# A change to a kernel

A Trainium2 kernel in Tile. Each change is traced through the code before it is run; then its result is given, and at the end why.

## The inputs

From the reference program:

~~~python
D_MODEL = 1024
BATCH = 1
SEQ = 512
DEPTH = 1
CHUNK = 64
Q_BLOCK = 128
EPS = 1e-6
D_FF = 2816
N_MOD = 9
GDN_HEADS = 4
GDN_DK = 128
GDN_DV = 128
CONV_K = 4
MLA_HEADS = 4
MLA_NOPE = 128
MLA_ROPE = 64
MLA_V = 128
MLA_Q_LORA = 384
MLA_KV_LORA = 256
ROPE_BASE = 10000.0
GDN_WIDTH = GDN_HEADS * GDN_DV
MLA_WIDTH = MLA_HEADS * MLA_V
MIX_WIDTH = GDN_WIDTH + MLA_WIDTH
IN_SPLITS = (GDN_HEADS * GDN_DK,
             GDN_HEADS * GDN_DK,
             GDN_WIDTH,
             GDN_WIDTH,
             GDN_HEADS,
             GDN_HEADS,
             MLA_Q_LORA,
             MLA_KV_LORA,
             MLA_ROPE)
N_IN = sum(IN_SPLITS)
IN_OFFSETS = tuple(int(o) for o in np.cumsum(IN_SPLITS)[:-1])
kernel_name = "hybrid_gdn_mla_macaron_adaln_block"
~~~

The reference program's inputs, by name, type and shape:

~~~text
x: float32 [1, 512, 1024]
c: float32 [1, 1024]
positions: int32 [1, 512]
w_ada: float32 [1, 1024, 9216]
b_ada: float32 [1, 9216]
ffn1_w_in: float32 [1, 1024, 5632]
ffn1_w_out: float32 [1, 2816, 1024]
w_in: float32 [1, 1024, 2760]
gdn_conv_w: float32 [1, 4, 1536]
gdn_a_log: float32 [1, 4]
gdn_dt_bias: float32 [1, 4]
gdn_norm_w: float32 [1, 128]
mla_q_norm_w: float32 [1, 384]
mla_w_uq: float32 [1, 384, 768]
mla_kv_norm_w: float32 [1, 256]
mla_w_ukv: float32 [1, 256, 1024]
qkn_q_nope: float32 [1, 128]
qkn_q_rope: float32 [1, 64]
qkn_k_nope: float32 [1, 128]
qkn_k_rope: float32 [1, 64]
mla_out_norm_w: float32 [1, 128]
w_out: float32 [1, 1024, 1024]
ffn2_w_in: float32 [1, 1024, 5632]
ffn2_w_out: float32 [1, 2816, 1024]
~~~

## The kernel

This version passes the check below. Parts that the changes do not touch are left out, as marked.

~~~python
import math
from contextlib import contextmanager
import numpy as np
import concourse.bass as bass
import concourse.tile as tile
from concourse import mybir
from concourse.masks import make_identity
from concourse._compat import with_exitstack
F32 = mybir.dt.float32
F32R = mybir.dt.float32r
I32 = mybir.dt.int32
AF = mybir.ActivationFunctionType
ALU = mybir.AluOpType
AX = mybir.AxisListType
P = 128
NT = 512
D = 1024
KT = D // P
NB = NT // P
DFF = 2816
FT = DFF // P
# ... lines 22 to 27 stand in the diff
        for g in list(gens):
            if next(g, "end") == "end":
                gens.remove(g)
class Side:
    def __init__(self, wide=1):
        self.todo, self.open, self.wide, self.at = [], [], wide, 0
    def add(self, *gens):
        self.todo.extend(gens)
    def step(self, n=1):
        for _ in range(n):
            while len(self.open) < self.wide and self.todo:
                self.open.append(self.todo.pop(0))
            if not self.open:
                return
            self.at %= len(self.open)
            if next(self.open[self.at], "end") == "end":
                self.open.pop(self.at)
            else:
                self.at += 1
# ... lines 47 to 49 left out
class Rates:
    def __init__(self, sides, rates):
        self.sides, self.rates, self.at = sides, rates, 0
    def step(self, n=1):
        self.at += n
        for side, r in zip(self.sides, self.rates):
            side.step(int(self.at * r + .01) - int((self.at - n) * r + .01))
class Block:
    def __init__(self, ctx, tc, ins, out):
        self.ctx, self.tc, self.nc, self.ins, self.out = ctx, tc, tc.nc, ins, out
        self.cp = ctx.enter_context(tc.tile_pool(name="cp", bufs=1))
        self.sp = ctx.enter_context(tc.tile_pool(name="sp", bufs=4))
        self.wp = ctx.enter_context(tc.tile_pool(name="wp", bufs=4))
        self.slots = ctx.enter_context(tc.tile_pool(name="slots", bufs=56))
        self.late = None
        self.psa = ctx.enter_context(tc.tile_pool(name="psa", bufs=3, space=bass.MemoryType.PSUM))
        self.psb = ctx.enter_context(tc.tile_pool(name="psb", bufs=5, space=bass.MemoryType.PSUM))
        self.n = 0
        self.mod = {}
        self.specs, self.ready = [], []
        self.tabled = None
    def name(self, s):
        self.n += 1
        return f"{s}{self.n}"
    def slot(self, dt=F32, s="s", late=False):
        pool = self.slots if not (late and self.late) else self.late
        return pool.tile([P, NT], dt, tag="slot", name=self.name(s))
    def const(self, shape, dt=F32, s="c"):
        n = self.name(s)
        return self.cp.tile(shape, dt, tag=n, name=n)
    def small(self, w, s="m", bufs=4):
        return self.sp.tile([P, w], F32, tag=f"{s}{w}", name=self.name(s), bufs=bufs)
    def acc(self):
        return self.psa.tile([P, NT], F32, tag="a", name=self.name("pa"))
    def aux(self):
        return self.psb.tile([P, NT], F32, tag="b", name=self.name("pb"))
    def load(self, dst, src):
        return self.nc.sync.dma_start(dst, src)
    @contextmanager
    def traced(self):
        every = self.nc.cur_bb.bb.instructions
        last, found = every[-1], []
        yield found
        found += every[next(k for k in reversed(range(len(every))) if every[k] is last) + 1:]
    def follow(self, ins, name):
        self.tc.add_manual_dep(ins, name, mybir.DependencyInfo(
            mybir.DependencyClass.NoSync, mybir.DependencyReason.DATA), reason="issue order")
    @contextmanager
    def in_order(self):
        with self.traced() as block:
            yield
        self.ends = {}
        for i in block:
            if i.engine in self.ends:
                self.follow(i, self.ends[i.engine])
            self.ends[i.engine] = i.name
    @contextmanager
    def matmuls_in_order(self, after=None):
# ... lines 108 to 117 left out
    def behind(self):
        ends = self.ends
# ... lines 120 to 124 left out
    def table(self, *args, **kw):
        ins = self.nc.scalar.activation(*args, **kw).ins
        if self.tabled:
            self.follow(ins, self.tabled)
        self.tabled = ins.name
    def rsqrt(self, v, n, y=None, t=None):
        nc = self.nc
        y = self.small(n, "ry", bufs=6) if y is None else y
# ... lines 133 to 140 left out
        for _ in range(3):
# ... lines 142 to 145 left out
    def split_w(self, raw, hi, lo):
        self.nc.scalar.copy(hi, raw)
        self.nc.vector.tensor_tensor(out=lo, in0=raw, in1=hi.bitcast(F32), op=ALU.subtract)
    def w_tiles(self):
        t = lambda dt, tag: self.wp.tile([P, 8, P], dt, tag=tag, name=self.name(tag))
        return t(F32, "wr"), t(F32R, "wh"), t(F32R, "wl")
    def unit(self, src, kts=8):
        raw, hi, lo = self.w_tiles()
        self.load(raw[:, :kts, :], src.rearrange("(k p) f -> p k f", p=P))
        self.split_w(raw[:, :kts, :], hi[:, :kts, :], lo[:, :kts, :])
        return hi, lo
    def unit_wide(self, src):
        raw, hi, lo = self.w_tiles()
        self.load(raw.rearrange("p (k e) f -> p k (e f)", k=4), src.rearrange("(k p) f -> p k f", p=P))
        self.split_w(raw, hi, lo)
        half = lambda w, e: w.rearrange("p (k e) f -> p k e f", k=4)[:, :, e, :]
        return [(half(hi, e), half(lo, e)) for e in range(2)]
    def unit_krab(self):
        w = self.ins["w_in"][0]
        raw, hi, lo = self.w_tiles()
        self.nc.gpsimd.memset(raw[:, :, 72:], 0.0)
        self.load(raw[:, :, 0:64], w[:, 2696:2760].rearrange("(k p) f -> p k f", p=P))
        self.load(raw[:, :, 64:72], w[:, 2048:2056].rearrange("(k p) f -> p k f", p=P))
        self.split_w(raw, hi, lo)
        return hi, lo
# ... lines 171 to 184 stand in the diff
        self.specs.append(self.unit_krab)
        for c0 in (512, 0, 1024, 1536):
            for h in range(4):
                cols(w, c0 + h * P)
# ... lines 189 to 195 stand in the diff
    def next_unit(self, ahead=1):
        self.prefetch(1 + ahead)
        return self.ready.pop(0)
    def mm3(self, out, wh, wl, xh, xl, start, stop):
        mm = self.nc.tensor.matmul
        mm(out, wh, xh, start=start, stop=False)
        mm(out, wh, xl, start=False, stop=False)
        mm(out, wl, xh, start=False, stop=stop)
    def dense(self, p, unit, xs, ts=slice(0, NT), k0=0, k1=KT, last=KT - 1, off=0):
        hi, lo = unit
        for k in range(k0, k1):
            xh, xl = xs[k + off]
            self.mm3(p[:, ts], hi[:, k, :], lo[:, k, :], xh[:, ts], xl[:, ts], k + off == 0, k + off == last)
    def setup(self):
        nc, ins = self.nc, self.ins
        self.vecs = self.slot(s="vecs")[:, :P]
        self.load(self.vecs[72:80, :], ins["c"].rearrange("o (t p) -> (o t) p", p=P))
        self.load(self.vecs[0:72, :], ins["b_ada"].rearrange("o (t p) -> (o t) p", p=P))
        xd = ins["x"][0]
        self.xtok = [[self.slot(s="xt") for _ in range(2)] for _ in range(NB)]
        for b in range(NB):
            for j in range(2):
                self.load(self.xtok[b][j], xd[b * P:(b + 1) * P, j * NT:(j + 1) * NT])
        self.ident = self.const([P, P], s="ident")
        make_identity(nc, self.ident)
        self.ones = self.const([P, P], s="ones")
        nc.gpsimd.memset(self.ones, 1.0)
        self.mhalf = self.const([P, 16], s="mhalf")
        nc.gpsimd.memset(self.mhalf, -0.5)
        nc.scalar.activation(self.small(1, "warm"), self.ones[:, 0:1], AF.Silu)
    def phase0(self):
        nc = self.nc
        xall = self.const([P, KT, NT], s="xT")
        self.xT = [xall[:, t, :] for t in range(KT)]
        ss = self.const([P, 2 * NB], s="ss")
# ... lines 231 to 233 left out
        self.sc = self.const([P, 8], s="sc")
        nc.scalar.activation(self.sc, pv[:, 72:80], AF.Silu)
        self.vT = self.const([P, 72], s="vT")
        nc.vector.tensor_copy(self.vT, pv[:, :72])
        self.sel4 = self.const([P, 1], s="sel4")
# ... lines 239 to 244 left out
        tiles = [(b, j) for b in range(NB) for j in range(2)]
# ... lines 246 to 263 left out
        def weights(kt):
            raw, hi, lo = loads[kt][1]
# ... lines 266 to 282 left out
        hh, hl = self.h[0]
        nc.scalar.activation(hh, t, AF.Identity, scale=self.c2[:, 0:1], bias=self.c1[:, 0:1])
# ... lines 285 to 289 left out
        for kt in range(KT):
            (hi, lo), (xh, xl) = w, self.h[kt]
            more = kt + 1 < KT
            if kt + 2 < KT:
                loads.append(self.phase0_load(kt + 2))
            if kt == 0:
                for j in range(6):
                    nc.tensor.matmul(pu[j], hi[:, j, :], xh, start=True, stop=False)
                rb = self.spread_diag(dg, NB)
            for j in range(6):
# ... lines 300 to 303 left out
                if j == 2 and more:
                    columns(kt + 1, *cols)
                    self.modulate([kt + 1], slice(0, NT), rb, self.c2, self.c1)
                    if kt == 0:
                        w = weights(kt + 1)
                if kt > 0:
                    self.mm3(pu[j], hi[:, j, :], lo[:, j, :], xh, xl, False, kt == KT - 1)
                else:
                    nc.tensor.matmul(pu[j], hi[:, j, :], xl, start=False, stop=False)
                    nc.tensor.matmul(pu[j], lo[:, j, :], xh, start=False, stop=False)
        return pu
    def phase0_load(self, kt):
        a1, win = self.ins["w_ada"][0], self.ins["ffn1_w_in"][0]
        a = self.p0.tile([P, KT, 2, P], F32, tag="ar", name=self.name("ar"))
        w = self.w_tiles()
        def ada():
            for m in range(2):
                self.load(a[:, :, m, :], a1[:, m * D + kt * P:m * D + (kt + 1) * P].rearrange("(k p) n -> p k n", p=P))
        ada()
        self.loaded = self.load(w[0][:, :6, :].rearrange("p (m j) f -> p m (j f)", m=2),
                  win[kt * P:(kt + 1) * P, :].rearrange("p (m f) -> p m f", m=2)[:, :, :384])
        return a, w
    def phase0_cols(self, kt, a):
        nc = self.nc
        pg = self.aux()
        for q in range(4):
            for e in range(2):
                kc = 2 * q + e
                nc.tensor.matmul(pg[32 * q:32 * q + 32, :256], self.sc[:, kc:kc + 1].to_broadcast([P, 32]),
                                 a[:, kc], start=(e == 0), stop=(e == 1), tile_position=(0, 32 * q))
        sg = self.slot(s="sg")[:, :256]
        nc.scalar.copy(sg, pg[:, :256])
# ... lines 336 to 341 stand in the diff
        nc = self.nc
        n = r.shape[1]
        dg = self.slot(s="dg")
        for i in range(n):
            nc.vector.tensor_scalar(out=dg[:, i * P:(i + 1) * P], in0=self.ident, scalar1=r[:, i:i + 1], scalar2=None,
                                    op0=ALU.mult)
        return dg
    def spread_diag(self, dg, n):
# ... lines 350 to 352 left out
        rb = self.slot(s="rb")
        nc.scalar.copy(rb[:, :n * P], pr[:, :n * P])
        return rb
    def modulate(self, kts, ts, rb, scale, shift):
        nc = self.nc
        w = ts.stop - ts.start
        def low(kt, t):
            hh, hl = self.h[kt]
            nc.vector.scalar_tensor_tensor(out=hl[:, ts], in0=t[:, :w], scalar=shift[:, kt:kt + 1],
                                           in1=hh[:, ts].bitcast(F32), op0=ALU.add, op1=ALU.subtract)
        last = None
        for kt in kts:
            t = self.slot(s="hm")
            nc.vector.scalar_tensor_tensor(out=t[:, :w], in0=self.xT[kt][:, ts], scalar=scale[:, kt:kt + 1], in1=rb[:, :w],
                                           op0=ALU.mult, op1=ALU.mult)
            nc.scalar.activation(self.h[kt][0][:, ts], t[:, :w], AF.Identity, bias=shift[:, kt:kt + 1])
            if last:
                low(*last)
            last = (kt, t)
        low(*last)
    def square_in(self, t, ts, acc):
        nc = self.nc
        w = ts.stop - ts.start
        if t == 0:
            nc.scalar.activation(acc[:, ts], self.xT[t][:, ts], AF.Square)
            return
        sq = self.slot(s="sq")
# ... lines 380 to 394 stand in the diff
        with self.matmuls_in_order(self.last_mm):
# ... lines 396 to 402 stand in the diff
                    drain(nb)
                    self.prefetch(1)
        return ps
    def colsum(self, sq):
        nc = self.nc
        n = sq.shape[1] // P
        pc = self.aux()
# ... lines 410 to 417 left out
    def ada_rest(self, groups, late=False):
        nc = self.nc
        a1 = self.ins["w_ada"][0]
        waiting = None
        def pair(kc, o):
            src = a1[kc * P:(kc + 2) * P, o:o + NT]
            if late:
                a = [self.slot(s="ar") for _ in range(2)]
                for e in range(2):
                    self.load(a[e], src[e * P:(e + 1) * P])
                return a
            a = self.early.tile([P, 2, NT], F32, tag="ar", name=self.name("ar"), bufs=3)
            self.load(a, src.rearrange("(k p) n -> p k n", p=P))
            return [a[:, e] for e in range(2)]
        for g in groups:
            accs = []
            for c in range(4 * g, min(4 * g + 4, 14)):
                acc = self.slot(s="aa") if late else self.early.tile([P, NT], F32, tag="aa", name=self.name("aa"), bufs=6)
                for kc in range(0, KT, 2):
                    for e, a in enumerate(pair(kc, 2 * D + c * NT)):
                        sc = self.sc[:, kc + e:kc + e + 1]
                        if kc + e == 0:
                            nc.vector.tensor_scalar(out=acc, in0=a, scalar1=sc, scalar2=None, op0=ALU.mult)
                        else:
                            nc.vector.scalar_tensor_tensor(out=acc, in0=a, scalar=sc, in1=acc, op0=ALU.mult, op1=ALU.add)
                    yield
                    if waiting and kc in (2, 4):
                        if next(waiting, "end") == "end":
                            waiting = None
                accs.append(acc)
            waiting = self.ada_columns(g, accs)
        yield
        yield
        for _ in waiting:
            yield
            yield
    def ada_columns(self, g, accs):
# ... lines 455 to 467 left out
        src = pt.rearrange("p (s q) -> p s q", s=4)[:, :, 0:32 * n:32]
        bias = self.vT[:, 16 + 16 * g:16 + 16 * g + 4 * n].rearrange("p (q s) -> p s q", s=4)
        nc.vector.tensor_tensor(out=col.rearrange("p (q s) -> p s q", s=4), in0=src, in1=bias, op=ALU.add)
        for h in range(n // 2):
            j = 2 + 2 * g + h
            part = col[:, 8 * h:8 * h + 8]
# ... lines 474 to 478 left out
    def glu(self, pg, pu, late=False):
        nc = self.nc
        s = self.slot(s="sg")
        nc.scalar.activation(s, pg, AF.Silu)
        a = self.slot(s="af")
        nc.vector.tensor_tensor(out=a, in0=s, in1=pu, op=ALU.mult)
        ah, al = self.slot(F32R, "ah", late), self.slot(F32R, "al", late)
        nc.scalar.copy(ah, a)
        nc.vector.tensor_tensor(out=al, in0=a, in1=ah.bitcast(F32), op=ALU.subtract)
        return ah, al
    def proj(self, p=None):
        u = self.next_unit()
        p = p or self.acc()
        self.dense(p, u, self.h)
        return p
    def late_enter(self, n):
        self.late_pool = self.tc.tile_pool(name="late", bufs=n)
        self.late = self.late_pool.__enter__()
    def late_exit(self):
        self.late_pool.__exit__(None, None, None)
        self.late = None
    def ffn1(self):
        with self.tc.tile_pool(name="p0", bufs=3) as self.p0:
            with self.in_order():
                pu = self.phase0()
        self.late_pool = self.tc.tile_pool(name="early", bufs=4)
        self.early = self.late_pool.__enter__()
        with self.behind():
            act = [self.glu(pu[f], pu[3 + f]) for f in range(3)]
        side, consts = Side(), Side()
        side.add(self.ada_rest((0, 1)))
        consts.add(self.mixer_consts())
        def units(f0, f1):
            for f in range(f0, f1):
                ps = []
                for _ in range(2):
                    u, p = self.next_unit(), self.acc()
                    for k in (0, 4):
                        self.dense(p, u, self.h, k0=k, k1=k + 4)
                    side.step()
                    ps.append(p)
                side.step(1)
                consts.step()
                act.append(self.glu(*ps, f >= 17))
        with self.behind():
            units(3, 6)
        units(6, 17)
        side.flush()
        self.late_exit()
# ... lines 528 to 542 stand in the diff
                u = units[i] if units else self.next_unit()
                if fine:
                    self.dense(p, u, act, ts, 0, 4, FT - 1, k0)
                    yield
# ... lines 547 to 575 stand in the diff
            drain(parts(last + 1, ha, units))
            self.new_h()
            na = self.norm_half(0, accum, norm)
            for i, _ in enumerate(parts(last + 1, hb, units, True)):
                if i in (1, 3, 4):
                    next(na, None)
                if i % 2:
                    self.prefetch(i // 2 + 1)
            for i, _ in enumerate(parts(last, hb)):
                drain(na)
                self.prefetch(3)
        return self.norm_half(1, accum, norm)
    def store(self, t, blocks):
        nc = self.nc
        b0, n = blocks[0], len(blocks)
        p = self.aux()
        for i, b in enumerate(blocks):
            nc.tensor.transpose(p[:, i * P:(i + 1) * P], self.xT[t][:, b * P:(b + 1) * P], self.ident)
        o = self.slot(s="o")
        nc.scalar.copy(o[:, :n * P], p[:, :n * P])
# ... lines 596 to 609 stand in the diff
        nc, ins = self.nc, self.ins
        cw = self.slot(s="cw")[:57, :P]
        pos_i = self.slot(I32, s="posi")[:NB, :P]
        vb = self.const([P, 136], s="vb")
        with self.tc.issue_after(self.loaded.ins):
            self.load(cw[:48, :], ins["gdn_conv_w"][0].rearrange("j (t p) -> (j t) p", p=P))
            self.load(pos_i, ins["positions"].rearrange("o (b p) -> (o b) p", p=P))
            row = 48
            self.vcol = {}
            for name, n in (("mla_q_norm_w", 3), ("mla_kv_norm_w", 2), ("gdn_norm_w", 1), ("qkn_q_nope", 1),
                            ("qkn_k_nope", 1), ("mla_out_norm_w", 1)):
                self.load(cw[row:row + n, :], ins[name].rearrange("o (t p) -> (o t) p", p=P))
# ... lines 622 to 624 left out
            for name, n in (("gdn_a_log", 4), ("gdn_dt_bias", 4), ("qkn_q_rope", 64), ("qkn_k_rope", 64)):
                self.load(vb[:, o:o + n], ins[name][0].partition_broadcast(P))
# ... lines 627 to 631 left out
        self.cwT = self.const([P, 57], s="cwT")
# ... lines 633 to 638 left out
        pos = self.const([P, NB], s="pos")
# ... lines 640 to 645 left out
        nc.vector.tensor_tensor(out=av, in0=self.bc(pos, NB, 32), in1=fr.unsqueeze(1).to_broadcast([P, NB, 32]),
# ... lines 647 to 652 left out
        for nm, gain, sc in (("q", self.gqr, 192.0 ** -0.5), ("k", self.gkr, 1.0)):
            both = self.slot(s="rope").rearrange("p (e b c) -> p e b c", e=2, b=NB)
            c, s = both[:, 0], both[:, 1]
            for j in range(2):
                gj = gain[:, 32 * j:32 * j + 32].unsqueeze(1).to_broadcast([P, NB, 32])
                go = gain[:, 32 - 32 * j:64 - 32 * j].unsqueeze(1).to_broadcast([P, NB, 32])
# ... lines 659 to 708 left out
        for _ in range(2):
# ... lines 710 to 741 left out
    def split(self, src, nm):
        nc = self.nc
        hi, lo = self.slot(F32R, nm + "h"), self.slot(F32R, nm + "l")
# ... lines 745 to 747 left out
    def mul(self, out, a, b, eng=None):
        (eng or self.nc.vector).tensor_tensor(out=out, in0=a, in1=b, op=ALU.mult)
# ... lines 750 to 756 left out
    def latents(self, nb):
# ... lines 758 to 762 left out
        ps = self.first_units(3, nb, 1, (6, 15, 14))
        def gather(ps):
            parts, acc = [], None
            for p in ps:
# ... lines 767 to 769 left out
                if acc is None:
                    acc = sq
# ... lines 772 to 775 left out
        qp, acc = gather(ps)
        ps = [pk]
# ... lines 778 to 780 left out
        kp, acc = gather(ps)
# ... lines 782 to 787 left out
    def lifts(self, lq, wq, lkv, wkv, s):
# ... lines 789 to 799 left out
        drain(gates)
    def up_weight(self, name, gain, kts, width):
# ... lines 802 to 809 left out
        for g in range(2):
            parts = []
            for kt in range(kts):
                hi, lo = self.slot(F32R, "uh"), self.slot(F32R, "ul")
# ... lines 814 to 823 left out
        ts = slice(b * P, (b + 1) * P)
        for kt, (wh, wl) in enumerate(ws):
# ... lines 826 to 828 left out
    def up(self, lat, ws, width):
        parts, r = lat
        out = [[None, None] for _ in range(NB)]
        for g in range(2):
            for b in range(NB):
                p = self.up_mm(parts, ws[g], width, b)
                t = self.slot(s="upo")
                self.nc.scalar.activation(t[:, :width], p[:, :width], AF.Copy, scale=r[:, b:b + 1])
                out[b][g] = t
                yield
        return out
    def up_kv(self, lat, ws, gen):
        nc = self.nc
        parts, r = lat
# ... lines 843 to 854 left out
    def gates(self):
# ... lines 856 to 858 left out
        t4 = lambda x: x.rearrange("p (b h) -> p b h", b=NB)
# ... lines 860 to 885 left out
        pg = self.aux()
# ... lines 887 to 893 left out
        self.eG, self.eD, self.gl = sm("eG"), sm("eD"), sm("gl")
# ... lines 895 to 928 left out
        nc.scalar.activation(a, p, AF.Copy, scale=wj(3))
# ... lines 930 to 955 left out
        self.kt = []
# ... lines 957 to 970 left out
    def by_pairs(self, dst, h, ed, kh, x):
        nc = self.nc
        pa = self.aux()
        for p in range(NB):
            ps = slice(p * P, (p + 1) * P)
            nc.tensor.matmul(pa[:, ps], kh[:, ps], x[:, ps], start=True, stop=True)
        for p in range(NB):
            ps = slice(p * P, (p + 1) * P)
# ... lines 979 to 982 left out
        self.at = [self.slot(s="at") for _ in range(NB)]
# ... lines 984 to 1032 left out
    def inverse(self, p):
# ... lines 1034 to 1036 left out
        at = self.at[p]
# ... lines 1038 to 1046 left out
        py = self.aux()
# ... lines 1048 to 1059 left out
        py, y = self.aux(), self.slot(s="Y")
# ... lines 1061 to 1083 left out
        py, y = self.aux(), self.slot(s="Y")
# ... lines 1085 to 1105 left out
        kt = self.kt[p]
# ... lines 1107 to 1127 left out
    def recur(self, p):
# ... lines 1129 to 1131 left out
        S, last = self.S, p == NB - 1
        ts = slice(p * P, (p + 1) * P)
# ... lines 1134 to 1185 left out
        ts = slice(p * P, (p + 1) * P)
# ... lines 1187 to 1208 left out
        self.nc.scalar.activation(t, pt, AF.Copy, scale=gain)
        return t
    def prep_q(self, q):
        nc = self.nc
        room = self.slot(s="sq3")
        s3, ve = room[:, :48], room[:, 48:80]
# ... lines 1215 to 1223 left out
        s3 = s3.rearrange("p (q e) -> p q e", e=3)
# ... lines 1225 to 1307 left out
    def attend(self, i, g, v):
        nc = self.nc
        n = (i + 1) * P
        ts = slice(i * P, (i + 1) * P)
        heads = (2 * g, 2 * g + 1)
        ps = [self.aux() for _ in heads]
# ... lines 1314 to 1330 left out
        both = 2 * n <= NT
        pT = []
        for e in range(2):
            if e == 0 or not both:
                pt = self.aux()
            at = e * n if both else 0
# ... lines 1337 to 1372 left out
        nc.scalar.activation(mh, pt, AF.Copy, scale=gain)
        nc.vector.scalar_tensor_tensor(out=ml, in0=pt, scalar=gain, in1=mh.bitcast(F32), op0=ALU.mult, op1=ALU.subtract)
    def mixer(self, nb):
# ... lines 1376 to 1381 left out
        self.ao, self.al, self.left, self.mixed = [None] * 4, [None] * 4, [NB] * 2, [None] * 8
# ... lines 1383 to 1388 left out
            def f(i, p):
                dst.append(self.conv(p, ct0 + i))
# ... lines 1391 to 1434 left out
        accum = self.slot(s="na")
# ... lines 1436 to 1443 left out
        while self.wk[1] is None or deltas.open or deltas.todo:
            chain.step(2)
            deltas.step()
            rest.step(4)
            if not rest.open and not rest.todo:
                fill.step(1)
        def loosely(side, n):
# ... lines 1451 to 1457 stand in the diff
            for p in range(NB):
                while self.wk[p] is None:
                    loosely(chain, 1)
                for _ in self.recur(p):
                    loosely(chain, 2)
                    loosely(rest, 4)
                    if not rest.open and not rest.todo:
# ... lines 1465 to 1468 left out
                if p == 1:
                    def half():
                        while len(gated.todo) + len(gated.open) > 2:
                            yield
                        yield from self.out_half(0, accum)
                    fill.add(half())
            while rest.open or rest.todo:
                loosely(rest, 1)
# ... lines 1477 to 1486 stand in the diff
            if t % 2 == 0:
                u = self.next_unit(ahead=1)
            p = self.acc()
            for k in range(4):
                self.dense(p, u[t % 2], self.mixed[4:], k0=k, k1=k + 1, last=3)
                if k < 3:
                    yield
            nc.vector.scalar_tensor_tensor(out=self.xT[t], in0=p, scalar=self.mod[5][:, t:t + 1], in1=self.xT[t],
                                           op0=ALU.mult, op1=ALU.add)
            yield
    def out_half(self, half, accum, na=None):
        nc = self.nc
        ts = slice(half * HALF, half * HALF + HALF)
        if half == 0:
            self.wide = []
        for t in range(KT):
            if half == 0 and t % 2 == 0:
                self.wide.append(self.next_unit(ahead=1 if t < 6 else 0))
            if half == 1 and t > 0 and t % 2 == 0:
                self.prefetch(t // 2)
            p = self.acc()
            self.dense(p, self.wide[t // 2][t % 2], self.mixed, ts, k1=4, last=3)
            yield
            nc.vector.scalar_tensor_tensor(out=self.xT[t][:, ts], in0=p[:, ts], scalar=self.mod[5][:, t:t + 1],
                                           in1=self.xT[t][:, ts], op0=ALU.mult, op1=ALU.add)
            self.square_in(t, ts, accum)
            if na and t in (1, 2, 5):
                next(na, None)
@with_exitstack
def tile_block(ctx, tc, ins, out):
    k = Block(ctx, tc, ins, out)
    k.plan_units()
    k.setup()
# ... lines 1520 to 1527 stand in the diff
def kernel(**inputs):
    import numpy as _np
    import concourse.bacc as _bacc
    from concourse.bass_utils import run_bass_kernel_spmd as _run
    nc = _bacc.Bacc("TRN2", target_bir_lowering=False, num_devices=1)
    arrays, ins = {}, {}
    for name in _INS:
        a = _np.ascontiguousarray(inputs[name])
        arrays[f"in_{name}"] = a
        ins[name] = nc.dram_tensor(f"in_{name}", a.shape, mybir.dt.from_np(a.dtype), kind="ExternalInput").ap()
    out = nc.dram_tensor("out_x", (1, NT, D), F32, kind="ExternalOutput").ap()
    with tile.TileContext(nc) as tc:
        tile_block(tc, ins, out)
    r = _run(nc, [arrays], core_ids=[0])
    return r.results[0]["out_x"]
~~~

## The check

Each version is built for the chip and then run in the instruction-level simulator with its race detector on. The run must end, and the outputs must be finite and agree with the reference within bounds. A version can fail by a data race, a semaphore race, a deadlock, NaN or inf, wrong values, a read of memory that it has not written, or a refusal by the build. The simulator fills memory that was never written with NaN and refuses most reads of bytes that still belong to an earlier tile. Tile gives a tile its slot at its first write; tiles of one tag take their slots in the order in which the code first writes them, while other ready work may be reordered; a deadlock over slots is found when the kernel is built. The race detector takes semaphore waits and drains, with what follows from them, as order. Queue order serves between TensorE's matmuls and transposes, except in the row-tile case below; on another engine it does not order a compute instruction's write after an earlier compute instruction's read, whatever the distance. It also counts as data races, when nothing orders them, two engines on one PSUM bank and 32-partition quadrant, reads included; two matmuls from different row tiles of one tiling mode into one bank and quadrant; and two Pool instructions in which different Q7 cores both read or both write the same 16 partitions, the cores being counted from each operand's start partition. A wait on an engine's compute instruction covers its earlier compute instructions. Most reads of SBUF or PSUM bytes last written under another tensor's name are refused, padding included.

## Change 1, to the kernel above

~~~diff
--- before.py
+++ after.py
@@ -22,6 +22,8 @@
 EPS = 1e-6
 HALF = NT // 2
 KPARTS = ((0, 8), (8, 8), (16, 6))
+PLAIN = 3
+STEPS = {0: "up0", 1: "up1", 3: "s2", 4: "s3", 6: "s1", 9: "s4", 12: "gate1"}
 def drain(*gens):
     gens = list(gens)
     while gens:
@@ -171,14 +173,15 @@
     def plan_units(self):
         ins = self.ins
         cols = lambda w, c: self.specs.append(lambda: self.unit(w[:, c:c + P]))
-        def ffn(w1, w2, first, ts):
-            for f in range(first, FT):
+        def up(w1, f0, f1):
+            for f in range(f0, f1):
                 cols(w1, f * P)
                 cols(w1, DFF + f * P)
-            for t in ts:
-                for k0, n in KPARTS:
-                    self.specs.append(lambda k0=k0, n=n, t=t: self.unit(w2[k0 * P:(k0 + n) * P, t * P:(t + 1) * P], n))
-        ffn(ins["ffn1_w_in"][0], ins["ffn1_w_out"][0], 3, [*range(KT), KT - 2])
+        up(ins["ffn1_w_in"][0], 3, FT)
+        w2 = ins["ffn1_w_out"][0]
+        for t in (*range(KT), KT - 2):
+            for k0, n in KPARTS:
+                self.specs.append(lambda k0=k0, n=n, t=t: self.unit(w2[k0 * P:(k0 + n) * P, t * P:(t + 1) * P], n))
         w = ins["w_in"][0]
         for c in (2056, 2184, 2312, 2440, 2568):
             cols(w, c)
@@ -189,7 +192,7 @@
         for r in (4, 0):
             for t in range(0, KT, 2):
                 self.specs.append(lambda r=r, t=t: self.unit_wide(ins["w_out"][0][r * P:(r + 4) * P, t * P:(t + 2) * P]))
-        ffn(ins["ffn2_w_in"][0], ins["ffn2_w_out"][0], 0, range(KT))
+        up(ins["ffn2_w_in"][0], 0, PLAIN)
     def prefetch(self, n):
         while len(self.ready) < n and self.specs:
             self.ready.append(self.specs.pop(0)())
@@ -336,6 +339,33 @@
         return sg, pg
     def new_h(self):
         self.h = [(self.slot(F32R, "hh"), self.slot(F32R, "hl")) for _ in range(KT)]
+    def new_forms(self):
+        self.tm = [self.slot(s="tm") for _ in range(KT)]
+        self.B = [[self.slot(F32R, "hb") for _ in range(2)] for _ in range(KT)]
+    def modulate_forms(self, kts, ts, rb, scale, shift):
+        nc = self.nc
+        for kt in kts:
+            t, b = self.tm[kt][:, ts], self.B[kt][ts.start // HALF]
+            nc.vector.scalar_tensor_tensor(out=t, in0=self.xT[kt][:, ts], scalar=scale[:, kt:kt + 1], in1=rb[:, :HALF],
+                                           op0=ALU.mult, op1=ALU.mult)
+            nc.scalar.activation(b[:, :HALF], t, AF.Identity, bias=shift[:, kt:kt + 1])
+        for kt in kts:
+            t, b = self.tm[kt][:, ts], self.B[kt][ts.start // HALF]
+            nc.vector.scalar_tensor_tensor(out=b[:, HALF:], in0=t, scalar=shift[:, kt:kt + 1],
+                                           in1=b[:, :HALF].bitcast(F32), op0=ALU.add, op1=ALU.subtract)
+    def mm_both(self, out, w, b, start, stop):
+        hi, lo = w
+        mm = self.nc.tensor.matmul
+        out2 = out.unsqueeze(1).to_broadcast([P, 2, HALF])
+        both = b.rearrange("p (e c) -> p e c", e=2)
+        first = [lambda **k: mm(out, lo, b[:, :HALF], **k), lambda **k: mm(out2, hi, both, **k)]
+        for i, f in enumerate(first if start else first[::-1]):
+            f(start=start and i == 0, stop=stop and i == 1, skip_group_check=True)
+    def dense_half(self, p, unit, half, k0, k1):
+        hi, lo = unit
+        ts = slice(half * HALF, half * HALF + HALF)
+        for k in range(k0, k1):
+            self.mm_both(p[:, ts], (hi[:, k, :], lo[:, k, :]), self.B[k][half], k == 0, k == KT - 1)
     def rstd_diag(self, v):
         return self.diag(self.rms_cols(v, v.shape[1], D))
     def diag(self, r):
@@ -380,15 +410,15 @@
         nc.scalar.activation(sq[:, :w], self.xT[t][:, ts], AF.Square)
         eng = nc.gpsimd if w < NT and ts.start == 0 else nc.vector
         eng.tensor_tensor(out=acc[:, ts], in0=acc[:, ts], in1=sq[:, :w], op=ALU.add)
-    def norm_half(self, half, acc, j):
+    def norm_half(self, half, acc, j, forms=False):
         ts = slice(half * HALF, half * HALF + HALF)
         dg = self.rstd_diag(self.colsum(acc[:, ts]))
         yield
         rb = self.spread_diag(dg, HALF // P)
         for k in range(0, KT, 2):
-            self.modulate(range(k, k + 2), ts, rb, self.mod[j + 1], self.mod[j])
-            yield
-    def first_units(self, n, nb, lead, marks):
+            (self.modulate_forms if forms else self.modulate)(range(k, k + 2), ts, rb, self.mod[j + 1], self.mod[j])
+            yield
+    def first_units(self, n, nb, lead, marks, forms=False):
         units = [self.next_unit(ahead=0) for _ in range(n)]
         ps = [self.acc() for _ in range(n)]
         first = [(kt, i) for kt in range(KT) for i in range(lead)] + [(kt, i) for i in range(lead, n) for kt in range(KT)]
@@ -396,7 +426,10 @@
             for half in range(2):
                 ts = slice(half * HALF, half * HALF + HALF)
                 for at, (kt, i) in enumerate([(kt, i) for kt in range(KT) for i in range(n)] if half else first):
-                    self.dense(ps[i], units[i], self.h, ts, kt, kt + 1)
+                    if forms:
+                        self.dense_half(ps[i], units[i], half, kt, kt + 1)
+                    else:
+                        self.dense(ps[i], units[i], self.h, ts, kt, kt + 1)
                     if half == 0 and at in marks:
                         next(nb, None)
                 if half == 0:
@@ -528,15 +561,14 @@
         self.late_enter(12)
         units(17, FT)
         return act
-    def down(self, act, gate, norm=None):
-        nc = self.nc
-        accum = self.slot(s="na") if norm else None
+    def down(self, act, gate, norm):
+        nc = self.nc
+        accum = self.slot(s="na")
         full, ha, hb = slice(0, NT), slice(0, HALF), slice(HALF, NT)
         def finish(t, ts, p):
             nc.vector.scalar_tensor_tensor(out=self.xT[t][:, ts], in0=p[:, ts], scalar=gate[:, t:t + 1],
                                            in1=self.xT[t][:, ts], op0=ALU.mult, op1=ALU.add)
-            if norm:
-                self.square_in(t, ts, accum)
+            self.square_in(t, ts, accum)
         def parts(t, ts, units=None, fine=False):
             p = self.acc()
             for i, (k0, n) in enumerate(KPARTS):
@@ -547,29 +579,15 @@
                 self.dense(p, u, act, ts, 4 if fine else 0, n, FT - 1, k0)
                 yield
             finish(t, ts, p)
-        last = KT - 2 if norm else KT - 1
+        last = KT - 2
         side = Side()
-        if norm:
-            side.add(self.ada_rest((2, 3), True))
+        side.add(self.ada_rest((2, 3), True))
         for t in range(last):
-            if norm and t == 1:
+            if t == 1:
                 self.masks()
             for i, _ in enumerate(parts(t, full)):
                 side.step((2, 1, 2)[i])
-                if not norm and i == 1 and t > 0:
-                    self.store(t - 1, range(NB))
         side.flush()
-        if not norm:
-            t = KT - 1
-            units = [self.next_unit(ahead=0) for _ in KPARTS]
-            for i, _ in enumerate(parts(t, ha, units)):
-                if i == 1:
-                    self.store(t - 1, range(NB))
-            for i, _ in enumerate(parts(t, hb, units)):
-                if i == 1:
-                    self.store(t, range(2))
-            self.store(t, range(2, 4))
-            return None
         drain(parts(last, ha))
         units = [self.next_unit(ahead=0) for _ in KPARTS]
         with self.matmuls_in_order():
@@ -596,14 +614,219 @@
         self.load(self.out[0][b0 * P:(b0 + n) * P, t * P:(t + 1) * P].rearrange("(b p) n -> p b n", p=P),
                   o[:, :n * P].rearrange("p (b n) -> p b n", b=n))
     def ffn2(self, nb):
-        act = []
-        ps = self.first_units(3, nb, 2, (7, 18, 15))
-        act.append(self.glu(ps[0], ps[1]))
-        act.append(self.glu(ps[2], self.proj(self.aux())))
-        for f in range(2, FT):
-            pg = self.proj()
-            act.append(self.glu(pg, self.proj(), f >= 17))
-        self.down(act, self.mod[8])
+        with self.tc.tile_pool(name="ws", bufs=1) as self.ws:
+            ps = self.first_units(PLAIN, nb, 2, (7, 18, 15), True)
+            with self.in_order():
+                self.ffn2_rest(ps)
+    def glu_forms(self, k, which):
+        nc, v = self.nc, self.nc.vector
+        a, b = self.tm[k], self.tm[k + 4]
+        lo, hi = slice(0, HALF), slice(HALF, NT)
+        shift = self.mod[6][:, k + 4:k + 5]
+        if which == 0:
+            self.tv[k] = t = self.slot(s="tv")
+            nc.gpsimd.tensor_tensor(out=t[:, lo], in0=a[:, lo], in1=a[:, hi], op=ALU.subtract)
+            v.scalar_tensor_tensor(out=t[:, hi], in0=b[:, hi], scalar=shift, in1=t[:, lo], op0=ALU.add, op1=ALU.add)
+            names = ("t1", "t2")
+        else:
+            old, t = self.tv[k], self.slot(s="tv")
+            v.scalar_tensor_tensor(out=t[:, lo], in0=b[:, hi], scalar=self.dsh[:, k:k + 1], in1=a[:, hi], op0=ALU.add,
+                                   op1=ALU.subtract)
+            v.scalar_tensor_tensor(out=t[:, hi], in0=b[:, lo], scalar=shift, in1=old[:, hi], op0=ALU.add,
+                                   op1=ALU.subtract, reverse1=True)
+            names = ("t3", "t4")
+        for name, part, eng in zip(names, (lo, hi), (nc.gpsimd, nc.vector) if which == 0 else (nc.vector, nc.gpsimd)):
+            f = self.slot(F32R, "hf")
+            self.T[name].append(f)
+            nc.scalar.copy(f[:, lo], t[:, part])
+            eng.tensor_tensor(out=f[:, hi], in0=t[:, part], in1=f[:, lo].bitcast(F32), op=ALU.subtract)
+    def pair_tasks(self, f, base, add):
+        nc, v, w = self.nc, self.nc.vector, self.ins["ffn2_w_in"][0]
+        r = {}
+        flat = lambda t: t.rearrange("p k f -> p (k f)")
+        A, B = slice(0, NT), slice(NT, 2 * NT)
+        def tiles(names, pool, tags, dt):
+            for n, tag in zip(names, tags):
+                r[n] = pool.tile([P, 2 * NT], dt, tag=tag, name=self.name(tag))
+        def load():
+            for n, c in (("g", f * P), ("u", DFF + f * P)):
+                t = self.wp.tile([P, 8, P], F32, tag="wr", name=self.name("wr"))
+                self.load(t, w[:, c:c + P].rearrange("(k p) f -> p k f", p=P))
+                r[n] = flat(t)
+        def sums():
+            tiles(("x", "y"), self.ws, ("sx", "sy"), F32)
+            v.tensor_tensor(out=r["y"][:, A], in0=r["g"][:, A], in1=r["g"][:, B], op=ALU.add)
+            nc.gpsimd.tensor_tensor(out=r["x"][:, A], in0=r["u"][:, A], in1=r["g"][:, A], op=ALU.add)
+        def sums2():
+            v.scalar_tensor_tensor(out=r["x"][:, B], in0=r["y"][:, A], scalar=-1.0, in1=r["u"][:, A], op0=ALU.mult,
+                                   op1=ALU.subtract)
+            nc.gpsimd.tensor_tensor(out=r["y"][:, B], in0=r["u"][:, B], in1=r["x"][:, B], op=ALU.subtract)
+        def hi(name, src, part=slice(0, 2 * NT)):
+            def go():
+                if name == "g1":
+                    r["g1h"], r["g1l"] = self.slot(F32R, "gh"), self.slot(F32R, "gl")
+                elif name == "y":
+                    tiles(("yh", "yl"), self.ws, ("yh", "yl"), F32R)
+                else:
+                    for e in "hl":
+                        r[name + e] = flat(self.wp.tile([P, 8, P], F32R, tag="w" + e, name=self.name("w" + e)))
+                nc.scalar.copy(r[name + "h"], r[src][:, part])
+            return go
+        def lo(name, src, part=slice(0, 2 * NT)):
+            def go():
+                v.tensor_tensor(out=r[name + "l"], in0=r[src][:, part], in1=r[name + "h"].bitcast(F32), op=ALU.subtract)
+            return go
+        def early_copy(name, part):
+            def go():
+                if name not in r:
+                    r[name] = self.slot(s=name)
+                nc.scalar.copy(r[name][:, part], r["A"][:, :HALF])
+            return go
+        L, H = slice(0, HALF), slice(HALF, NT)
+        def both():
+            r["cc"] = self.slot(s="cc")
+            v.tensor_tensor(out=r["cc"], in0=r["xp"], in1=r["BC"], op=ALU.add)
+        def gate0():
+            v.tensor_tensor(out=r["uc"][:, H], in0=r["uc"][:, L], in1=r["BC"][:, H], op=ALU.add)
+            nc.scalar.activation(r["uc"][:, H], r["uc"][:, H], AF.Silu, scale=-1.0)
+        def gate1():
+            nc.scalar.activation(r["cc"][:, H], r["cc"][:, H], AF.Silu, scale=-1.0)
+        def act1():
+            v.tensor_tensor(out=r["cc"][:, H], in0=r["cc"][:, H], in1=r["A"][:, :HALF], op=ALU.mult)
+        def act0():
+            v.tensor_tensor(out=r["cc"][:, L], in0=r["cc"][:, L], in1=r["uc"][:, H], op=ALU.mult)
+            r["ah"] = self.slot(F32R, "ah")
+            nc.scalar.copy(r["ah"], r["cc"])
+        def act_low():
+            al = self.slot(F32R, "al")
+            v.tensor_tensor(out=al, in0=r["cc"], in1=r["ah"].bitcast(F32), op=ALU.subtract)
+            self.act.append((r["ah"], al))
+        for at, go in ((-13, load), (-8, sums), (-5, sums2), (-6, hi("u", "u")), (-4, lo("u", "u")), (-4, hi("x", "x")),
+                       (-3, lo("x", "x")), (-3, hi("y", "y")), (-2, lo("y", "y")), (-1, hi("g1", "g", B)),
+                       (0, lo("g1", "g", B)), (1, early_copy("xp", L)), (4, early_copy("uc", L)), (7, early_copy("xp", H)),
+                       (8, both), (9, gate1), (11, act1), (13, gate0), (15, act0), (16, act_low)):
+            add(base + at, go)
+        return r
+    def product(self, r, what):
+        if "A" not in r:
+            r["A"], r["BC"] = self.aux(), self.aux()
+        L, H = slice(0, HALF), slice(HALF, NT)
+        b = lambda k0, e: [self.B[k][e] for k in range(k0, k0 + 4)]
+        out, w, part, xs, start, stop = {
+            "up0": (r["A"][:, L], "u", 0, b(0, 0), True, False), "up1": (r["BC"][:, L], "u", 1, b(4, 0), True, True),
+            "s2": (r["A"][:, L], "x", 1, self.T["t2"], False, False), "s3": (r["BC"][:, H], "x", 0, self.T["t3"], True, False),
+            "s1": (r["A"][:, L], "y", 0, self.T["t1"], False, False), "s4": (r["A"][:, L], "y", 1, b(4, 1), False, True),
+            "gate1": (r["BC"][:, H], "g1", 0, self.T["t4"], False, True)}[what]
+        for k in range(4):
+            c = slice(part * NT + k * P, part * NT + k * P + P)
+            self.mm_both(out, (r[w + "h"][:, c], r[w + "l"][:, c]), xs[k], start and k == 0, stop and k == 3)
+    def ffn2_rest(self, ps):
+        nc = self.nc
+        self.act, self.tv = [], [None] * 4
+        self.T = {n: [] for n in ("t1", "t2", "t3", "t4")}
+        sh = self.mod[6]
+        self.dsh = self.const([P, 4], s="dsh")
+        nc.vector.tensor_tensor(out=self.dsh, in0=sh[:, 4:8], in1=sh[:, 0:4], op=ALU.subtract)
+        tasks = {}
+        add = lambda at, go: tasks.setdefault(at, []).append(go)
+        n = FT - PLAIN
+        pairs = [self.pair_tasks(PLAIN + j, 7 * j, add) for j in range(n)]
+        def tick(to):
+            for at in sorted(t for t in tasks if t <= to):
+                for go in tasks.pop(at):
+                    go()
+        tick(-13)
+        forms = [lambda k=k, e=e: self.glu_forms(k, e) for e in range(2) for k in range(4)]
+        self.act.append(self.glu(ps[0], ps[1]))
+        prev, at = ps[2], -12
+        for i in range(3, 2 * PLAIN):
+            p, u = self.acc(), self.next_unit(ahead=1 if i + 1 < 2 * PLAIN else 0)
+            for half in range(2):
+                for k in (0, 4):
+                    self.dense_half(p, u, half, k, k + 4)
+                    if forms:
+                        forms.pop(0)()
+                    tick(at)
+                    at += 1
+            if i % 2:
+                self.act.append(self.glu(prev, p))
+            prev = p
+        w2 = self.ins["ffn2_w_out"][0]
+        gate = self.mod[8]
+        def unit(t, k0, m):
+            return self.unit(w2[k0 * P:(k0 + m) * P, t * P:(t + 1) * P], m)
+        def finish(t, ts, p):
+            nc.vector.scalar_tensor_tensor(out=self.xT[t][:, ts], in0=p[:, ts], scalar=gate[:, t:t + 1],
+                                           in1=self.xT[t][:, ts], op0=ALU.mult, op1=ALU.add)
+        def down(k0, m, held):
+            full = slice(0, NT)
+            units = [unit(t, k0, m) for t in range(2)]
+            yield
+            acts = self.act[k0:k0 + m]
+            for t in range(KT):
+                if t + 2 < KT:
+                    units.append(unit(t + 2, k0, m))
+                if t == KT - 2:
+                    for go in held:
+                        go()
+                p = self.acc()
+                self.dense(p, units[t], acts, full, 0, m, m - 1)
+                finish(t, full, p)
+        ends = {KPARTS[c][0] + KPARTS[c][1] - 1 - PLAIN: KPARTS[c] for c in range(2)}
+        stop = 7 * (n - 1)
+        waiting = None
+        for s in range(0, stop + 13):
+            i = (s - 12) // 7
+            if (s - 12) % 7 == 0 and i in ends:
+                held = tasks.pop(7 * (i + 4) - 13, [])
+                waiting = down(*ends[i], held)
+                next(waiting)
+                late = held
+            tick(s)
+            if waiting and (s - 17) % 7 == 0:
+                drain(waiting)
+                waiting = None
+            for j in range(n):
+                if s - 7 * j in STEPS:
+                    self.product(pairs[j], STEPS[s - 7 * j])
+            if s == stop + 3:
+                k0, m = KPARTS[2]
+                units = [unit(t, k0, m) for t in range(2)]
+                accs = [self.acc() for _ in range(3)]
+                open_ = lambda t, a, b: self.dense(accs[t], units[t], self.act[k0:], slice(0, NT), a, b, m - 1)
+            if s == stop + 7:
+                open_(0, 0, 4)
+                units.append(unit(2, k0, m))
+            if s == stop + 10:
+                open_(1, 0, 2)
+        tick(stop + 13)
+        open_(1, 2, 4)
+        open_(2, 0, 4)
+        tick(stop + 16)
+        units.append(unit(3, k0, m))
+        full = slice(0, NT)
+        for t in range(KT):
+            if t < 3:
+                p = accs[t]
+                open_(t, 4, 6)
+            elif t < KT - 1:
+                p = self.acc()
+                self.dense(p, units[t], self.act[k0:], full, 0, m, m - 1)
+            if 4 <= t + 2 < KT and t >= 2:
+                units.append(unit(t + 2, k0, m))
+            if t < KT - 1:
+                finish(t, full, p)
+            if t > 0:
+                self.store(t - 1, range(NB))
+        t = KT - 1
+        p = self.acc()
+        for half in range(2):
+            ts = slice(half * HALF, half * HALF + HALF)
+            self.dense(p, units[t], self.act[k0:], ts, 0, m, m - 1)
+            finish(t, ts, p)
+            if half:
+                self.store(t, range(2))
+        self.store(t, range(2, 4))
     def bc(self, col, n, w=P):
         return col.unsqueeze(2).to_broadcast([col.shape[0], n, w])
     def mixer_consts(self):
@@ -1451,7 +1674,7 @@
             with self.traced() as block:
                 side.step(n)
             self.loose.update(i.name for i in block)
-        na = self.norm_half(0, accum, 6)
+        na = self.norm_half(0, accum, 6, True)
         self.mixed[:4] = [(self.slot(F32R, "mh"), self.slot(F32R, "ml")) for _ in range(4)]
         with self.matmuls_in_order():
             gated = Side(wide=NB)
@@ -1477,10 +1700,10 @@
             fill.step(4)
             gated.flush()
             fill.flush()
-            self.new_h()
+            self.new_forms()
             drain(self.out_half(1, accum, na))
             drain(na)
-        return self.norm_half(1, accum, 6)
+        return self.norm_half(1, accum, 6, True)
     def out_attended(self):
         nc = self.nc
         for t in range(KT):
@@ -1520,8 +1743,8 @@
     act = k.ffn1()
     nb = k.down(act, k.mod[2], 3)
     nb = k.mixer(nb)
+    k.late_exit()
     k.ffn2(nb)
-    k.late_exit()
 _INS = ['x', 'c', 'positions', 'w_ada', 'b_ada', 'ffn1_w_in', 'ffn1_w_out', 'w_in', 'gdn_conv_w', 'gdn_a_log',
         'gdn_dt_bias', 'gdn_norm_w', 'mla_q_norm_w', 'mla_w_uq', 'mla_kv_norm_w', 'mla_w_ukv', 'qkn_q_nope',
         'qkn_q_rope', 'qkn_k_nope', 'qkn_k_rope', 'mla_out_norm_w', 'w_out', 'ffn2_w_in', 'ffn2_w_out']
~~~

### Trace

1. Hunks in order.
 - Constants: `PLAIN = 3` and a step table `STEPS`.
 - `plan_units`: ffn2 now contributes only three f's of up weights; its down weights are loaded elsewhere.
 - `new_forms`, `modulate_forms`: 8 `tm` slots and 16 `hb` slots replace the 16 `hh`/`hl` slots.
 - `mm_both`, `dense_half`: matmuls whose output repeats 256 columns twice.
 - `norm_half`, `first_units`: a `forms` flag.
 - `down`: the branch without `norm` is removed.
 - `ffn2`: pool `ws` (tags sx, sy, yh, yl), `glu_forms`, `pair_tasks`, `product`, `ffn2_rest`.
 - `mixer`: forms are requested. `tile_block`: `late_exit` moves before `ffn2`.

2. Forms layout. `b[:, :HALF]` takes the high part and `b[:, HALF:]` the low part for one half of the tokens. `dense_half` walks k 0..7 into `p[:, ts]`, with start at k = 0 and stop at k = 7. The second half's start clears the bank's bits, but the first half is complete by then in both `first_units` (half is the outer loop) and `ffn2_rest`. No partial sum is lost.

3. `mm_both` arithmetic. At a start the order is lo·bh (plain, start), then hi·[bh|bl] onto the repeated output. Otherwise the order is reversed. The terms are hi·bh + hi·bl + lo·bh, the same three as `mm3`. The start matmul never carries the repeated output, so each visit should accumulate where bits are set. The Trainium skill does not say how a matmul output with a zero step behaves. This stays an unsettled risk.

4. Do the seven products give the right result? Let B11, B21 be half 0 of k 0–3 and 4–7, and B12, B22 be half 1.
 - t1 = B11−B12, t2 = B22+t1, t3 = B22−B12 (shift difference `dsh`), t4 = t2−B21, taking `reverse1` as in1 minus the left result.
 - x_A = u0+g0, y_A = g0+g1, x_B = −y_A−u0, y_B = u1−x_B.
 - With g negated this is the Winograd form. `both` gives P1+P2 = u on half 0 in L, and −g on half 1 in H. `gate0` gives −g on half 0. A after s4 holds u on half 1. `scale=-1.0` restores the sign.
 The algebra agrees.

5. PSUM for one pair. up0 starts A[L]. `early_copy("xp", L)` at 1 runs before the step 1 product and reads P1. s2 at 3 and the copy at 4 give U2; s1 at 6 and the copy at 7 give U4; s4 comes at 9. In BC, up1 starts and stops at 1, and s3 at 4 starts BC[H], which clears the bits of a completed up1. gate1 at 12 accumulates on BC[H], whose bits s3 set. The flags hold.

6. Task timetable. `add` is `tasks.setdefault(at, []).append(go)` with key `base + at` and base = 7j. Several pairs therefore share one key. For each pair the offsets congruent to 1 modulo 7 are −13 (`load`), −6 (`hi("u","u")`), 1 (`early_copy("xp", L)`), 8 (`both`) and 15 (`act0`). Does anything remove a whole key while meaning only one task?

7. The main loop has `held = tasks.pop(7 * (i + 4) - 13, [])`. With PLAIN = 3, `ends` is {0+8−1−3 = 4: (0, 8), 8+8−1−3 = 12: (8, 8)}. First trips: s = 0 to 11 give i < 0, and s = 12, 19, 26, 33 give i = 0, 1, 2, 3, none in `ends`. At s = 40, (40−12) % 7 = 0 and i = 4, so key 7·8 − 13 = 43 is popped. Its list is:
 - j = 4: 28+15 = 43, `act0`
 - j = 5: 35+8 = 43, `both`
 - j = 6: 42+1 = 43, `early_copy("xp", L)`
 - j = 7: 49−6 = 43, `hi("u", "u")`
 - j = 8: 56−13 = 43, `load`
 All five leave `tasks`, not just the load of pair 8.

8. When are they run again? Only by `for go in held: go()` inside `down`, at t = KT−2. `next(waiting)` at s = 40 stops at `yield`, before that loop. The generator is drained when `(s - 17) % 7 == 0`, so at s = 45 (28 % 7 = 0), after `tick(45)`. s = 41, 42, 43 and 44 are not drain points: 24, 25, 26 and 27 are not multiples of 7.

9. Ticks between: `tick(43)` finds no key 43. `tick(44)` pops key 44, whose earliest-added task is j = 4 at 28+16 = 44, `act_low`. It runs `al = self.slot(F32R, "al")` and then reads `r["ah"].bitcast(F32)`. Who sets `r["ah"]`? Only `act0`: `r["ah"] = self.slot(F32R, "ah")`. The helper `hi` writes "g1h", "yh", "uh" and "xh", never "ah". Each `pair_tasks` call has its own `r = {}`, so pair 3's entry does not serve. The lookup raises a KeyError while the kernel is being traced. Even without that, `gate1` of j = 5 (35+9 = 44) would miss `r["cc"]`, which the held `both` creates.

10. Could `act0` of pair 4 have run already? `tick(40)` and earlier take only keys up to 40, and the pop at s = 40 precedes `tick(s)`. The plain phase ticks −13 to −1. Nothing else touches key 43, so the question closes on the failing side. Nothing printed catches the exception.

11. Remaining places, briefly. At s = 133 `open_(0, 0, 4)` would need act 16–19; act 19 belongs to j = 16, appended at 128, so that count would suffice. Act 21 (j = 18) would come at 142 = stop+16, before `open_(t, 4, 6)`. `late_exit` comes after the mixer's emitted reads of late tiles. GpSimd in `glu_forms` and `sums` names only SBUF tiles. The second pop (s = 96, key 99) would repeat the same collision.

12. Weighing: the zero-step output of step 3 and slot pressure are possibilities. The missing key is certain and independent of scheduling, since it arises while the instructions are still being issued in Python, before slots are assigned or anything is simulated. The forecast is that the build stops with a missing `"ah"` entry at s = 44, so no kernel is produced.

Verdict before the run: the build refuses it (chance of passing: 4 in 100).

### Result

The version was refused by the build.

~~~text
AssertionError: Matmult output 0 (pa1332_6514): the access pattern [[512, 128], [0, 2], [1, 256]] ([step, count] pairs, steps in elements) names some elements more than once. No semaphore wait can go between two writes of one instruction, and bass does not define which of them stays (an accumulating DMA loses additions). Name each element once, or split the instruction into several, each waiting for the one before to complete.
  line 430, in first_units: self.dense_half(ps[i], units[i], half, kt, kt + 1)
  line 368, in dense_half: self.mm_both(p[:, ts], (hi[:, k, :], lo[:, k, :]), self.B[k][half], k == 0, k == KT - 1)
  line 363, in mm_both: f(start=start and i == 0, stop=stop and i == 1, skip_group_check=True)
  line 361, in <lambda>: first = [lambda **k: mm(out, lo, b[:, :HALF], **k), lambda **k: mm(out2, hi, both, **k)]
~~~

## Trying a fix

The message rejects the moving matmul in `mm_both`: `out2` has step 0, count 2 over 256 columns, so each PSUM element is named twice. Step 3 left exactly this as a risk. Every call goes through `mm_both`, so a repair there covers `dense_half` and `product`: hi·bh and hi·bl must be separate matmuls on `out`. Two later faults stand behind it. As steps 7 to 9 hold, `tasks.pop` takes five tasks at key 43; only the last added, the load of pair 8, may be held. And `yh`, `yl` live from offset -3 to `s4` at 9, while pairs are 7 apart: with one buffer, `hi` for pair 1 at 4 waits for `s4`, which waits for the ScalarE copy at 7 queued behind it. Two buffers are needed.

~~~diff
--- before.py
+++ after.py
@@ -357,9 +357,7 @@
         hi, lo = w
         mm = self.nc.tensor.matmul
-        out2 = out.unsqueeze(1).to_broadcast([P, 2, HALF])
-        both = b.rearrange("p (e c) -> p e c", e=2)
-        first = [lambda **k: mm(out, lo, b[:, :HALF], **k), lambda **k: mm(out2, hi, both, **k)]
-        for i, f in enumerate(first if start else first[::-1]):
-            f(start=start and i == 0, stop=stop and i == 1, skip_group_check=True)
+        first = [(lo, b[:, :HALF]), (hi, b[:, :HALF]), (hi, b[:, HALF:])]
+        for i, (wt, x) in enumerate(first if start else first[::-1]):
+            mm(out, wt, x, start=start and i == 0, stop=stop and i == 2, skip_group_check=True)
     def dense_half(self, p, unit, half, k0, k1):
         hi, lo = unit
@@ -648,5 +646,5 @@
         def tiles(names, pool, tags, dt):
             for n, tag in zip(names, tags):
-                r[n] = pool.tile([P, 2 * NT], dt, tag=tag, name=self.name(tag))
+                r[n] = pool.tile([P, 2 * NT], dt, tag=tag, name=self.name(tag), bufs=2 if tag in ("yh", "yl") else 1)
         def load():
             for n, c in (("g", f * P), ("u", DFF + f * P)):
@@ -779,5 +777,5 @@
             i = (s - 12) // 7
             if (s - 12) % 7 == 0 and i in ends:
-                held = tasks.pop(7 * (i + 4) - 13, [])
+                held = [tasks[7 * (i + 4) - 13].pop()]
                 waiting = down(*ends[i], held)
                 next(waiting)
~~~

Each matmul now names its 256 output columns once, with start on the first of three and stop on the third. Keys 43 and 99 keep four tasks and give up only the load. The extra `yh` and `yl` buffers raise `ws` from 16 to 24 KiB per partition, the size of the `late` pool already closed, so space likely suffices. Slot pressure in `slots`, about 52 of 56, and untested code such as `reverse1` remain the risks. Chance of passing: 57 in 100.

The patched version passed the check.

The run confirms that the three changed places together build and pass. It does not prove the key hunk or the two `yh` and `yl` buffers singly, and the patched version was not run on a chip. The patch cures the fault for the check. It gives up the merged hi product, so a visit takes three matmuls, not two, and `ws` takes 8 KiB more. The load could instead be kept apart from `tasks` in `pair_tasks`.

## Why change 1 failed

The rule that decides the case comes from the message: one instruction may name each element of its output once, since no wait fits between two of its writes. The Trainium skill's page on DMA gives a like rule for DMA destinations. `skip_group_check=True` does not lift it. Before the change `mm3` protected these lines: its three products went out as separate matmuls, all on the same columns but each naming a column once, and the Trainium skill's TensorE page has matmuls complete in program order.

Two further rules rest on the code, since no run showed either fault alone. A list taken with `pop` from `tasks` carries the tasks of every pair that shares the key. A tile that outlives the distance between pairs needs a second buffer when `in_order` puts its next write ahead of the work that frees the first.

On a chip. The build refuses this version, so no program exists and nothing reaches a chip.

The trace in hindsight. The outcome was foretold, but by a wrong cause. Step 9 decided the forecast. Step 3 quoted the real site but left it as "an unsettled risk"; the result settles that doubt as a refusal.

Step 12 is false: "the build stops with a missing `"ah"` entry at s = 44". The build stops inside `first_units`, before `ffn2_rest` starts. Step 12 also ranked "the zero-step output" among "possibilities", whereas it stops every build of this version.

The collision of steps 6 to 10 recounts correctly from the code, but no run reached it unmended. The patched version removes it. Step 11 passed over the lifetime of `yh` and `yl`, which the patched version also changes.

To carry over. When a change reshapes the output of an instruction, write out its [step, count] pairs and treat a pattern that names an element more than once, such as a step of 0 with a count above 1, as a refusal by the builder. Check this at the first call site before tracing anything that is emitted later.
